# A change to a kernel

A Trainium2 kernel in Tile for eight cores. Each change is traced through the code before it is run; then its result is given, and at the end why.

## The inputs

From the reference program:

~~~python
D_MODEL = 1024
BATCH = 1
SEQ = 1024
DEPTH = 2
N_META = 16
BLOCK = 128
PAD = BLOCK - N_META
WINDOW = 128
ROPE_THETA = 10000.0
HEAD_DIM = 64
A_HEADS = 4
A_KV_HEADS = 2
A_WIDTH = A_HEADS * HEAD_DIM
B_HEADS = 4
B_QK_DIM = HEAD_DIM
B_V_DIM = 2 * HEAD_DIM
B_WIDTH = B_HEADS * B_V_DIM
C_HEADS = 4
C_DK = HEAD_DIM
C_DV = HEAD_DIM
C_WIDTH = C_HEADS * C_DV
C_CHUNK = 16
D_MIX = A_WIDTH + B_WIDTH + C_WIDTH
IN_SPLITS = (A_WIDTH, A_KV_HEADS * HEAD_DIM, A_KV_HEADS * HEAD_DIM, A_WIDTH,
             2 * B_HEADS * B_QK_DIM, 2 * B_HEADS * B_QK_DIM, B_WIDTH, B_WIDTH,
             C_HEADS * C_DK, C_WIDTH, C_HEADS * C_DK, C_HEADS * C_DK, C_WIDTH)
N_IN = sum(IN_SPLITS)
ALPHA = (2 * DEPTH) ** 0.25
BETA = (8 * DEPTH) ** -0.25
LN_EPS = 1e-5
RMS_EPS = 1e-6
NEG = -1e30
F_MIN = 1e-30
kernel_name = "hymba_style_bidir_hybrid_block"
_drawn_inputs = setup_float32
def setup_float32(seed: int = 0) -> dict:
    key = jax.random.key(0)
    ks = jax.random.split(key, 14)
    nrm = jax.random.normal
    return {
        "x": nrm(ks[0], (BATCH, SEQ, D_MODEL), jnp.float32),
        "meta": nrm(ks[1], (N_META, D_MODEL), jnp.float32),
        "emb_ln_g": 1.0 + 0.02 * nrm(ks[2], (D_MODEL,), jnp.float32),
        "emb_ln_b": 0.02 * nrm(ks[3], (D_MODEL,), jnp.float32),
        "w_in": nrm(ks[4], (DEPTH, D_MODEL, N_IN), jnp.float32) * D_MODEL ** -0.5,
        "w_out": nrm(ks[5], (DEPTH, D_MIX, D_MODEL), jnp.float32) * (D_MIX ** -0.5) * BETA,
        "a_sink": 0.5 * nrm(ks[6], (DEPTH, A_HEADS), jnp.float32),
        "b_lam": 0.1 * nrm(ks[7], (DEPTH, 4, B_QK_DIM), jnp.float32),
        "b_subln_w": 1.0 + 0.02 * nrm(ks[8], (DEPTH, B_WIDTH), jnp.float32),
        "c_lb_logits": 0.5 * nrm(ks[9], (DEPTH, C_HEADS * C_DK), jnp.float32),
        "c_norm_w": 1.0 + 0.02 * nrm(ks[10], (DEPTH, C_WIDTH), jnp.float32),
        "ln_g": 1.0 + 0.02 * nrm(ks[11], (DEPTH, D_MODEL), jnp.float32),
        "ln_b": 0.02 * nrm(ks[12], (DEPTH, D_MODEL), jnp.float32),
    }
def setup_float32(seed=0):
    import zlib
    import numpy as np
    out = dict(_drawn_inputs(seed))
    spreads = {}
    factors = {'meta': 3.306,
     'a_sink': 64.0,
     'b_subln_w': 23.769,
     'c_lb_logits': 6.551,
     'c_norm_w': 25.026}
    for name, (base, spread) in spreads.items():
        noise = np.random.default_rng([zlib.crc32(name.encode()), seed]).standard_normal(out[name].shape)
        drawn = base * np.exp(spread * noise) if base else spread * noise
        out[name] = __import__('jax').numpy.asarray(drawn.astype(out[name].dtype))
    for name, factor in factors.items():
        out[name] = (out[name] * factor).astype(out[name].dtype)
    return out
def setup_inputs():
    return {k: jnp.asarray(v).astype(jnp.bfloat16) for k, v in setup_float32(0).items()}
~~~

## The kernel

This version passes the check below. Parts that the changes do not touch are left out, as marked.

~~~python
import math
import numpy as np
import ml_dtypes
import concourse.bass as bass
from concourse import mybir
BF = mybir.dt.bfloat16
F32 = mybir.dt.float32
AF = mybir.ActivationFunctionType
ALU = mybir.AluOpType
AX = mybir.AxisListType
RG = [list(range(8))]
ET = mybir.EngineType
ORDERED = {ET.PE, ET.Activation, ET.DVE, ET.Pool, ET.SP}
D = 1024
NM = 16
# ... lines 16 to 26 left out
def _decay_sums(n):
# ... lines 28 to 30 left out
    for j in (1, 2, 3):
        out.append((u // 4 == s // 4) & (u > s) & (u % 4 <= j))
    for j in (1, 2, 3):
        out.append((u // 16 == s // 16) & (u > s) & ((u // 4) % 4 < j) & ((s // 4) % 4 < j))
    for m in (16, 32, 64):
        same = u // (2 * m) == s // (2 * m)
        second = (s // m) % 2 == 1
        out.append(same & np.where(second, (u // m % 2 == 1) & (u <= s), (u // m % 2 == 0) & (u > s)))
    return [o.astype(np.float32) for o in out]
def _constants():
# ... lines 41 to 54 left out
    swap = np.zeros((128, 128))
    swap[p ^ 32, p] = 1.0
# ... lines 57 to 69 left out
    ss = np.arange(128)[:, None]
    mi = ((ss // 4 == t // 4) & (ss <= t)).astype(np.float32)
    mm = ((ss // 16 == t // 16) & (ss // 4 < t // 4)).astype(np.float32)
    fl = lambda a: a[::-1, ::-1]
    mub = fl(((ss // 16 < t // 16)).astype(np.float32))
# ... lines 75 to 81 left out
    parts = [ident, swap, fw.reshape(128, -1), bw.reshape(128, -1), mfw.reshape(128, -1), mbw.reshape(128, -1),
             endf, endb, masks.reshape(128, -1), m16s.reshape(128, -1)]
    names = ["ident", "swap", "fw", "bw", "mfw", "mbw", "endf", "endb", "masks", "m16"]
# ... lines 85 to 118 left out
def kernel(tc, ins, outs):
    nc = tc.nc
    V, S, G, PE, SY = nc.vector, nc.scalar, nc.gpsimd, nc.tensor, nc.sync
# ... lines 122 to 127 left out
    with tc.sbuf_pool(name="const", bufs=1) as cp, tc.sbuf_pool(name="wts", bufs=1) as wp, \
            tc.sbuf_pool(name="act", bufs=1) as ap, tc.sbuf_pool(name="work", bufs=2) as kp, \
            tc.psum_pool(name="p2", bufs=2) as pp2, tc.psum_pool(name="p1", bufs=4) as pp1, \
            tc.manual_schedule(engines=ORDERED):
        def ps2(dt=F32):
            return pp2.tile([128, 1024], dt, name="ps2")
        def ps1():
            return pp1.tile([128, 512], F32, name="ps1")
# ... lines 136 to 151 left out
        S.dma_start(out=tab[:, 0:256], in_=dr["tab"][:, 0:256])
        def tb(n):
            o, w = off[n]
            return tab[:, o:o + w]
        ident = tb("ident")
# ... lines 157 to 204 left out
        class Exchange:
            def __init__(self, everies):
                self.cm = tc.collective(replica_groups=RG, shared_outs=[e[:] for e in everies], sems=len(everies))
                self.cc = self.cm.__enter__()
                self.left = list(zip(everies, self.cc.sems))
            def send(self, mine):
                every, sem = self.left.pop(0)
                inc = self.cc.remote_dma_broadcast_einops(every[:], mine[:], remote_sem=sem, repeat="R p f -> S p R f")
                self.cc.wait_inc(sem, inc, acquire=[every[:]])
                if not self.left:
                    self.cm.__exit__(None, None, None)
        every1s, every2s = [], []
        for l in range(2):
            every1s.append([ap.tile([128, 8, w], BF, name="every" + n_) for n_, w in (("K", 512), ("V", 512), ("A", 256))])
            every2s.append(ap.tile([128, 8, 260], BF, name="every2"))
        exchanges = [Exchange(every1s[0])]
        mone = cp.tile([128, 2], F32, name="mone")
        G.memset(mone[:], -1.0)
        def warm(p, n):
            for _ in range(n):
                PE.matmul(p[:, 0:512], zeros[:, 0:128], zeros[:], start=True, stop=True)
        warm(ps2(), 16)
# ... lines 227 to 257 left out
        def setup_small():
# ... lines 259 to 268 left out
        def setup_lb(step):
            if step == 0:
                V.tensor_tensor(lb1[:, 0, :], clb[:, 0, :], clb[:, 1, :], op=ALU.max)
            elif step == 1:
                for l in (1, 0):
                    G.tensor_tensor(lb1[:, l, :], clb[:, l, :], lb1[:, 0, :], op=ALU.subtract)
            elif step == 2:
                S.activation(lb1[:], lb1[:], AF.Exp)
            else:
                lbs = kp.tile([128, 256], F32, name="lbs", tag="f2", bufs=4)
                G.tensor_tensor(lbs[:], lb1[:, 0, :], lb1[:, 1, :], op=ALU.add)
                V.reciprocal(lbs[:], lbs[:])
                for l in range(2):
                    G.tensor_tensor(lb1[:, l, :], lb1[:, l, :], lbs[:], op=ALU.mult)
        def stats(src, n, tagp):
            st = kp.tile([128, 2, 6], F32, name="st" + tagp)
            for i in range(2):
                V.bn_stats(st[:n, i, :], src[:n, i * 512:(i + 1) * 512])
# ... lines 287 to 291 left out
        def layer_norm_out(dst, h):
# ... lines 293 to 297 left out
            for c in hs:
                V.scalar_tensor_tensor(dst[:, c], h[:, c], mv[:, 2:3], b[:, c], op0=ALU.mult, op1=ALU.add)
        def transpose_rows(dst, src, n, c0, k0, k1, on=None):
            p = pp1.tile([128, 8, 128], BF, name="ps1")
            for k in range(k0, k1):
                PE.transpose(p[:, k, 0:n], src[0:n, k * 128:(k + 1) * 128], ident[0:n, 0:n])
            if on is V:
                V.tensor_copy(dst[:, k0:k1, c0:c0 + n], p[:, k0:k1, 0:n])
            else:
                S.activation(dst[:, k0:k1, c0:c0 + n], p[:, k0:k1, 0:n], AF.Copy)
# ... lines 308 to 311 left out
        def norm_a(src, n, gb, tagp):
            mv = stats(src, n, tagp)
            hx = ap.tile([128, 8, n], BF, name="hT" + tagp)
            xh = kp.tile([n, D], BF, name="xh" + tagp, tag="hb" if n == 128 else "th", bufs=1)
            return dict(mv=mv, hx=hx, xh=xh, n=n, gb=gb, src=src)
        def norm_x(N):
            for i in range(2):
                c = slice(512 * i, 512 * i + 512)
                V.tensor_scalar(N["xh"][:, c], N["src"][:N["n"], c], N["mv"][:N["n"], 0:1], N["mv"][:N["n"], 2:3], op0=ALU.subtract, op1=ALU.mult)
        def norm_t(N):
            n, xh = N["n"], N["xh"]
            N["ps"] = []
            for i in range(2):
                p = pp1.tile([128, 4, 128], BF, name="ps1")
                N["ps"].append(p)
                for k in range(4):
                    PE.transpose(p[:, k, 0:n], xh[:, (4 * i + k) * 128:(4 * i + k + 1) * 128], ident[0:n, 0:n])
        def norm_e(N):
            hx, gb, ps, n = N["hx"], N["gb"], N.pop("ps"), N["n"]
# ... lines 331 to 336 left out
        def norm_rows(h, src, n, mv):
            nm = kp.tile([128, 1], F32, name="nmr")
            V.scalar_tensor_tensor(nm[:n], mv[:n, 0:1], -1.0, mv[:n, 2:3], op0=ALU.mult, op1=ALU.mult)
            S.activation(h[:n], src[:n], AF.Identity, scale=mv[:n, 2:3], bias=nm[:n])
# ... lines 341 to 347 left out
        sl = lambda a, w=128: slice(a, a + w)
        def behind(dma, ins_):
            tc.add_manual_dep(dma.ins, ins_.ins.name, sync, reason="behind the exchange")
        def proj_T(dst, W, cols, hx):
            for k in range(8):
                PE.matmul(dst, W[:, k, cols], hx[:, k, :], start=(k == 0), stop=(k == 7))
        def proj(dst, W, c0, w, hx):
            for k in range(8):
                PE.matmul(dst, hx[:, k, :], W[:, k, c0:c0 + w], start=(k == 0), stop=(k == 7))
        class Rope:
            def __init__(self, W, colss, hx, meta=False):
                n, w = len(colss), NM if meta else 128
                self.n, self.w, self.c0 = n, w, 128 if meta else 0
                tg = "m" if meta else ""
                p = ps1()
                pv = p[:, 0:n * w].rearrange("p (n t) -> p n t", n=n)
                for i, cs in enumerate(colss):
                    proj_T(pv[:, i, :], W, cs, hx)
# ... lines 366 to 375 stand in the diff
        def rms_rows(ss, n, nh, w, fac, c):
            G.tensor_scalar(ss, ss, fac / (w * c * c), 1e-6 / (c * c), op0=ALU.mult, op1=ALU.add)
            G.tensor_tensor(ss, ss, half[:n, 0:nh], op=ALU.pow)
        def layer(l, hT, W, mv, src, meta_in):
            last = l == 1
            Wk, Wc, Wq, Wg = W
            (everyK, everyV, everyA), every2 = every1s[l], every2s[l]
            cB, cC = 0.5 * (1.0 - lam_inits[l]), 0.25
            R = {}
            mineK = kp.tile([128, 512], BF, name="mineK", bufs=1)
            mineV = kp.tile([128, 512], BF, name="mineV", bufs=1)
            mineA = kp.tile([128, 256], BF, name="mineA", bufs=1)
            kmeta = kp.tile([128, 5, NM], BF, name="kmeta", bufs=1)
            vmeta = kp.tile([NM, 640], BF, name="vmeta", bufs=1)
            qTm = kp.tile([128, 6, NM], BF, name="qTm", bufs=1)
            qc = kp.tile([128, 2, TT], BF, name="qc", bufs=1)
            gt = kp.tile([128, D], BF, name="gt", bufs=1)
            gtm = kp.tile([NM, D], BF, name="gtm", bufs=1)
# ... lines 394 to 398 left out
            def put_k(i0):
                def put(t1, t2, n):
                    R["k"] = V.tensor_tensor(mk4[:, i0:i0 + n, :], t1[:, 0:n, :], t2[:, 0:n, :], op=ALU.add)
                return put
            def put_q(i0):
                def put(t1, t2, n):
# ... lines 405 to 407 left out
                return put
            def gates(n, hx, nd, tagp):
                w = 256 * nd
                pz = ps2()
# ... lines 412 to 415 left out
                if tagp == "o" and l:
                    S.preload_act_table_set("natural_log_exp_and_others")
# ... lines 418 to 433 left out
                else:
# ... lines 435 to 438 left out
                    for d in range(nd):
                        cs = slice(d * 256, d * 256 + 256)
                        G.tensor_tensor(kk[:n, cs], a[:n, cs], lb1[:n, 0, :], op=ALU.mult)
                        V.tensor_tensor(b[:n, cs], b[:n, cs], lb1[:n, 0, :], op=ALU.mult)
                        V.tensor_tensor(b[:n, cs], b[:n, cs], lb1[:n, 1, :], op=ALU.add)
# ... lines 444 to 452 left out
                pe = ps1()
                PE.matmul(pe[:n, 0:256], tb("endf")[0:n, 0:n], lf[:n, 0:256], start=True, stop=True)
                if nd == 2:
                    PE.matmul(pe[:n, 256:512], tb("endb")[0:n, 0:n], lf[:n, 256:512], start=True, stop=True)
# ... lines 457 to 461 left out
                pu = ps1()
                if tagp == "o":
# ... lines 464 to 466 left out
                    pl = ps1()
# ... lines 468 to 475 left out
                        V.tensor_copy(m2v[64 * q:64 * q + 64], puv[64 * q:64 * q + 64, :, 64 * q:64 * q + 64])
                    exchanges.pop().send(mine2)
                else:
                    for t in range(2):
                        PE.matmul(pu[:, t * 128:(t + 1) * 128], kh[:NM, t * 128:(t + 1) * 128], ic[:NM, t * 128:(t + 1) * 128], start=True, stop=True)
                    yield
                    um = R["um"] = kp.tile([128, 2, 64], BF, name="um", bufs=1)
                    puv = pu[:, 0:256].rearrange("p (t v) -> p t v", t=2)
                    for q in range(2):
                        V.tensor_copy(um[64 * q:64 * q + 64], puv[64 * q:64 * q + 64, :, 64 * q:64 * q + 64])
            def meta_values():
                p, p2 = ps1(), ps1()
                proj(p[:NM, :], Wk, 512, 512, R["hTm"])
                proj(p2[:NM, 0:128], Wk, 1152, 128, R["hTm"])
                S.activation(vmeta[:, 0:512], p[:NM, :], AF.Copy)
                S.activation(vmeta[:, 512:640], p2[:NM, 0:128], AF.Copy)
# ... lines 492 to 498 stand in the diff
                    G.tensor_copy(qmbd[r].rearrange("p (h x) -> p h x", h=4)[:, :, c * 16:c * 16 + 16], qTm[r, 0:4, :])
                    G.tensor_copy(qam[r, 2 * c:2 * c + 2, :], qTm[r, 4:6, :])
            def c_queries(hx, c0, w):
                pq = ps1()
                pqv = pq[:, 0:2 * w].rearrange("p (n t) -> p n t", n=2)
                for i in range(2):
                    proj_T(pqv[:, i, :], Wc, sl(i * 128), hx)
                th = kp.tile([128, D], BF, name="th", bufs=1)
                thq = th[:, 0:2 * w].rearrange("p (n t) -> p n t", n=2)
                S.activation(thq, pqv, AF.Tanh, scale=0.5)
                V.scalar_tensor_tensor(qc[:, :, c0:c0 + w], thq, 1.0, pqv, op0=ALU.add, op1=ALU.mult)
            def gates_proj(hx, n):
                p = R["gp", n] = ps2()
                for i in range(2):
                    proj(p[:n, i * 512:(i + 1) * 512], Wg, i * 512, 512, hx)
            def gates_tanh(g, n):
                p = R.pop(("gp", n))
                th = kp.tile([128, D], BF, name="th", bufs=1)
                for i in range(2):
                    cs = sl(i * 512, 512)
                    S.activation(th[:n, cs], p[:n, cs], AF.Tanh, scale=0.5)
                    V.scalar_tensor_tensor(g[:n, cs], th[:n, cs], 1.0, p[:n, cs], op0=ALU.add, op1=ALU.mult)
# ... lines 521 to 525 left out
            def b_meta_scores():
                pme = ps1()
                for i in range(8):
                    PE.matmul(pme[:, i * 16:i * 16 + 16], qz[:, i // 2, i % 2, :], kmeta[:, i // 2, :], start=True, stop=True)
                sme = R["sme"] = kp.tile([128, 8, NM], F32, name="sme", bufs=1)
                S.activation(sme[:].rearrange("p a b -> p (a b)"), pme[:, 0:128], AF.Copy)
                mxm = R["mxm"] = kp.tile([128, 8], F32, name="mxm", bufs=1)
                V.tensor_reduce(mxm[:], sme[:], axis=AX.X, op=ALU.max)
            def b_s(i):
                hh, c = i // 2, i % 2
                p = R["p", i] = ps2()
# ... lines 537 to 543 left out
            def b_exp(i):
                hh, c = i // 2, i % 2
                p, nb = R.pop(("p", i)), R.pop(("nb", i))
# ... lines 547 to 560 left out
            def b_t(hh):
                P, zz = R["P", hh]
                dg = R.pop(("dg", hh))
                po = R["po", hh] = ps1()
                pts = R["pT", hh] = [ps1(), ps1()]
                for g in range(2):
                    for k in range(4):
                        o, b = pts[g][:, k * 128:(k + 1) * 128], sl((4 * g + k) * 128)
                        PE.matmul(o, P[:, 0, b], ident, start=True, stop=False)
                        PE.matmul(o, P[:, 1, b], dg[:], start=False, stop=True)
                PE.matmul(po[:NM, 128:256], P[:, 0, 1024:1040], ident, start=True, stop=False)
                PE.matmul(po[:NM, 128:256], P[:, 1, 1024:1040], dg[:], start=False, stop=True)
            def b_te(hh, g):
# ... lines 574 to 580 left out
                else:
                    V.tensor_copy(av, pts[g][:])
                    V.tensor_copy(aT[:NM, 8, :], R["po", hh][:NM, 128:256])
            def b_av(hh):
                aT, po = R.pop(("aT", hh)), R["po", hh]
                R["zz", hh] = R.pop(("P", hh))[1]
                for k in range(8):
                    PE.matmul(po[:, 0:128], aT[:, k, :], everyV[:, k, hh * 128:hh * 128 + 128], start=(k == 0), stop=False)
                PE.matmul(po[:, 0:128], aT[:NM, 8, :], vBm[:, hh, :], start=False, stop=True)
            def b_sq(hh):
                po, zz = R["po", hh], R["zz", hh]
                sq = kp.tile([128, 128], BF, name="sq")
                S.activation(sq[:], po[:, 0:128], AF.Square, scale=zz[:, 6:7], accum_out=ss4[:, hh:hh + 1])
                S.activation(ob[:, hh, :], R.pop(("po", hh))[:, 0:128], AF.Copy)
# ... lines 595 to 601 left out
            def a_s(kv):
                p = R["pa", kv] = ps2()
# ... lines 604 to 616 left out
            def a_exp(kv):
                p, za = R.pop(("pa", kv)), R["za", kv]
# ... lines 619 to 627 left out
            def a_t(kv):
                PA = R.pop(("PA", kv))
                pT = pp1.tile([128, 8, 128], BF, name="ps1")
# ... lines 631 to 637 left out
            def a_av(kv):
                aT, za = R.pop(("aTa", kv)), R.pop(("za", kv))
                po = ps1()
                for j in range(2):
                    o = po[:, j * 64:j * 64 + 64]
# ... lines 643 to 645 left out
                for j in range(2):
                    cs = sl((2 * kv + j) * 64, 64)
                    V.scalar_tensor_tensor(y[:, cs], po[:, j * 64:j * 64 + 64], za[:, 3, j:j + 1], gt[:, cs], op0=ALU.mult, op1=ALU.mult)
            NT = T if last else TT
            def c_keys():
                kT = R["kT"] = kp.tile([128, 4, TT], BF, name="kT", bufs=1)
                R["EX"] = kp.tile([128, 4, NV, TT], BF, name="EX", bufs=1)
                pk = pp1.tile([128, 4, 256], BF, name="ps1")
                for t in range(4):
                    PE.transpose(pk[:, t, 0:128], R["kko"][:, t * 128:(t + 1) * 128], ident)
                    if not last:
                        PE.transpose(pk[:, t, 128:TT], R["kkm"][:NM, t * 128:(t + 1) * 128], ident[:NM, :NM])
                S.activation(kT[:, :, 0:NT], pk[:, :, 0:NT], AF.Copy)
            def c_sums(t):
                kT, EX, lf = R["kT"], R["EX"], R["lfo"]
                d = t // 2
                Tm = tb("fw" if d == 0 else "bw")
                ls = lf[:, t * 128:(t + 1) * 128]
                for v0, nv in ((0, 4), (4, 4), (8, 3)):
                    pa = ps1()
                    PE.matmul(pa[:, 0:nv * 128], ls, Tm[:, v0 * 128:(v0 + nv) * 128], start=True, stop=True)
                    if v0 == 8 and not last:
                        PE.matmul(pa[:, 384:512], R["lfm"][:NM, t * 128:(t + 1) * 128], tb("mfw" if d == 0 else "mbw")[:NM, :], start=True, stop=True)
                    S.activation(EX[:, t, v0:v0 + nv, 0:128], pa[:, 0:nv * 128].rearrange("p (v s) -> p v s", v=nv), AF.Exp)
                    if v0 == 8 and not last:
                        S.activation(EX[:, t, 0:8, 128:TT], pa[:, 384:512].rearrange("p (v s) -> p v s", v=8), AF.Exp)
            def c_scale(t, E1, E2):
                kT, EX = R["kT"], R["EX"]
                d = t // 2
                E1.tensor_tensor(EX[:, t, 2:8, 0:NT], EX[:, t, 2:8, 0:NT], kT[:, t:t + 1, 0:NT].broadcast_to([128, 6, NT]), op=ALU.mult)
                qv = qc[:, t % 2:t % 2 + 1, 0:NT]
                V.tensor_tensor(EX[:, t, 0:2, 0:NT], EX[:, t, 0:2, 0:NT], qv.broadcast_to([128, 2, NT]), op=ALU.mult)
                if t % 2:
                    for li, m in enumerate((16, 32, 64)):
                        for half_, f in ((1 - d, qc[:, :, 0:128]), (d, kT[:, t - 1:t + 1, 0:128])):
                            for b in range(64 // m):
                                lo = 2 * m * b + m * half_
                                e = EX[:, t - 1:t + 1, V_L + li, lo:lo + m]
                                E2.tensor_tensor(e, e, f[:, :, lo:lo + m], op=ALU.mult)
# ... lines 685 to 702 left out
            mkv = tb("masks").rearrange("p (m s) -> p m s", m=5)
            def c_scores():
                AT = R["AT"] = kp.tile([128, 3, 2, 4, 128], BF, name="AT", bufs=1)
                psi, psm = ps2(), ps2()
                siv = psi[:].rearrange("p (a t s) -> p a t s", a=2, t=4)
                smv = psm[:].rearrange("p (a t s) -> p a t s", a=2, t=4)
                small_scores(siv, smv, 0, 128)
                for i, sv in ((0, siv), (1, smv)):
                    for par in range(2):
                        V.tensor_tensor(AT[:, i, par].rearrange("p (d x) s -> p d x s", d=2), sv[:, par].rearrange("p (d x) s -> p d x s", d=2),
                                        mkv[:, 2 * i:2 * i + 2, :].unsqueeze(2).broadcast_to([128, 2, 2, 128]), op=ALU.mult)
            def c_upper():
                AT, EX = R["AT"], R["EX"]
                for par in range(2):
                    psu = ps1()
# ... lines 718 to 720 left out
                    for t in range(4):
                        d = t // 2
                        for li, m in enumerate((64, 32, 16)):
# ... lines 724 to 734 left out
            def c_meta_scores():
                psc = ps2()
# ... lines 737 to 739 left out
                V.tensor_tensor(ATm[:].rearrange("p a i t s -> p a (i t s)"), psc[:NM].rearrange("p (a x) -> p a x", a=2)[:, :, 0:128],
                                tb("m16")[:NM].unsqueeze(1).broadcast_to([NM, 2, 128]), op=ALU.mult)
            def c_weights():
# ... lines 743 to 749 left out
                for i, sh in enumerate((1, 2, 4)):
# ... lines 751 to 767 left out
            def c_products():
                WFe, WBe, um = R["WFe"], R["WBe"], R["um"]
                UA = every2[:, :, 0:256].rearrange("p r (t v) -> p r t v", t=4)
                XX = kp.tile([128, 17, 2, 64], BF, name="XX", tag="AT", bufs=1)
                Xf, Xb = R["Xf"], R["Xb"] = XX[:, 0:9], XX[:, 9:17]
                bc = lambda w, n: w.unsqueeze(3).broadcast_to([128, n, 2, 64])
                G.tensor_tensor(Xf[:, 0], um[:], WFe[:, 0, :].unsqueeze(2).broadcast_to([128, 2, 64]), op=ALU.mult)
                G.tensor_tensor(Xf[:, 1:9], UA[:, :, 0:2, :], bc(WFe[:, 1:9, :], 8), op=ALU.mult)
                G.tensor_tensor(Xb, UA[:, :, 2:4, :], bc(WBe[:, 0], 8), op=ALU.mult)
                if not last:
                    Xm = R["Xm"] = kp.tile([128, 8, 2, 64], BF, name="Xm", tag="aT", bufs=3)
                    G.tensor_tensor(Xm[:], UA[:, :, 2:4, :], bc(WBe[:, 1], 8), op=ALU.mult)
            def c_states():
                pst = ps1()
                sets = [("Xf", 9), ("Xb", 8)] + ([] if last else [("Xm", 8)])
                for i, (nm, n) in enumerate(sets):
                    X = R.pop(nm)
                    for j in range(n):
                        PE.matmul(pst[:, i * 128:i * 128 + 128], ident, X[:, j].rearrange("p t v -> p (t v)"), start=(j == 0), stop=(j == n - 1))
                nst = 2 * len(sets)
# ... lines 788 to 799 stand in the diff
            def c_values():
                AT, EX, ic = R["AT"], R["EX"], R["ico"]
                py = R["py"] = ps1()
                for pr in range(2):
                    o = py[:, pr * 128:(pr + 1) * 128]
                    PE.matmul(o, EX[:, pr, V_QF, 0:128], Sbd[:, pr, :], start=True, stop=False, skip_group_check=True)
                    PE.matmul(o, EX[:, 2 + pr, V_QF, 0:128], Sbd[:, 2 + pr, :], start=False, stop=False, skip_group_check=True)
                    for par in range(2):
                        hd = 2 * pr + par
                        oh = py[:, hd * 64:(hd + 1) * 64]
                        for t in (pr, 2 + pr):
                            for i in range(3):
                                PE.matmul(oh, AT[:, i, par, t, :], ic[:, hd * 64:(hd + 1) * 64], start=False, stop=(i == 2 and t > 1), skip_group_check=True)
            ym = kp.tile([NM, D], BF, name="ym", tag="hmb", bufs=1)
            def mb_s():
                p, pb = R["mp"] = ps2(), ps1()
# ... lines 816 to 821 left out
            def mb_sm():
                p, pb = R.pop("mp")
# ... lines 824 to 837 left out
            def mb_t():
                P, wsum = R.pop("mP"), R["wsum"]
                pT, pm = ps1(), ps1()
# ... lines 841 to 846 left out
            def mb_av():
                aT = R.pop("maT")
                pom = R["pom"] = ps1()
                for hh in range(4):
                    o = pom[:NM, hh * 128:(hh + 1) * 128]
                    for k in range(8):
                        PE.matmul(o, aT[:, k, hh * 16:hh * 16 + 16], everyV[:, k, hh * 128:hh * 128 + 128], start=(k == 0), stop=False)
                    PE.matmul(o, aT[:NM, 8, hh * 16:hh * 16 + 16], vBm[:, hh, :], start=False, stop=True)
            def mb_o():
                pom = R.pop("pom")
# ... lines 857 to 861 left out
                for hh in range(4):
                    cs = slice(256 + hh * 128, 384 + hh * 128)
                    V.scalar_tensor_tensor(ym[:, cs], pom[:NM, hh * 128:(hh + 1) * 128], ssm[:, hh:hh + 1], gtm[:, cs], op0=ALU.mult, op1=ALU.mult)
            def ma_s():
                pa = R["mpa"] = ps1()
# ... lines 867 to 870 left out
            def ma_sm():
                pa = R.pop("mpa")
# ... lines 873 to 884 left out
            def ma_t():
                Pa, dga = R.pop("mPa"), R.pop("dga")
                pt = ps1()
# ... lines 888 to 892 left out
            def ma_av():
                aTa = R.pop("maTa")
                pov = ps1()
                for hh in range(4):
                    kv = hh // 2
                    o = pov[:NM, hh * 64:(hh + 1) * 64]
                    PE.matmul(o, aTa[:, 0, hh * 16:hh * 16 + 16], everyA[:, 0, 128 + kv * 64:192 + kv * 64], start=True, stop=False)
                    PE.matmul(o, aTa[:NM, 1, hh * 16:hh * 16 + 16], vAm[:, kv, :], start=False, stop=True)
                V.tensor_tensor(ym[:, 0:256], pov[:NM, 0:256], gtm[:, 0:256], op=ALU.mult)
            def meta_c():
                EX, ATm, icm = R["EX"], R["ATm"], R["icm"]
                pym = R["pym"] = ps1()
                for pr in range(2):
                    o = pym[:NM, pr * 128:(pr + 1) * 128]
                    PE.matmul(o, EX[:, 2 + pr, V_QF, 128:TT], Sbd[:, 4 + pr, :], start=True, stop=False, skip_group_check=True)
                    for par in range(2):
                        hd = 2 * pr + par
                        oh = pym[:NM, hd * 64:(hd + 1) * 64]
                        for t in (pr, 2 + pr):
# ... lines 912 to 918 stand in the diff
                    PE.matmul(pom[:NM, :], yT[:, k, 128:TT], R["Wo"][:, k, i * 512:(i + 1) * 512], start=(k == 0), stop=(k == 7))
                return pom
            def meta_res(i, pom):
                V.scalar_tensor_tensor(hm[:, i * 512:(i + 1) * 512], hm[:, i * 512:(i + 1) * 512], ALPHA, pom[:NM, :], op0=ALU.mult, op1=ALU.add)
            k0 = Rope(Wk, [sl(0), sl(128)], hT)
            k1 = Rope(Wk, [sl(256), sl(384)], hT)
            k0.finish(put_k(0))
            k1.finish(put_k(2))
            ex = exchanges.pop()
            ex.send(mineK)
            p, p2 = ps1(), ps1()
            proj(p[:], Wk, 512, 512, hT)
            S.activation(mineV[:], p[:], AF.Copy)
            ex.send(mineV)
            kA = Rope(Wk, [sl(1024)], hT)
            proj(p2[:, 0:128], Wk, 1152, 128, hT)
            S.activation(mineA[:, 128:256], p2[:, 0:128], AF.Copy)
            kA.finish(lambda t1, t2, n: V.tensor_tensor(mineA[:, 0:128], t1[:, 0, :], t2[:, 0, :], op=ALU.add))
            ex.send(mineA)
            exchanges.append(Exchange([every2]))
# ... lines 939 to 948 stand in the diff
            def load_band():
                for b, r0 in ((0, (pid + 7) % 8), (2, (pid + 1) % 8)):
                    SY.dma_start(out=kbd[:, b, :], in_=everyA[:, bass.ds(r0, 1), 0:128].squeeze(1))
                    SY.dma_start(out=vbd[:, b, :], in_=everyA[:, bass.ds(r0, 1), 128:256].squeeze(1))
            def load_wo():
                Wo = R["Wo"] = wp.tile([128, 8, D], BF, name="Wo", tag="Wg")
                wv = ins["w_out"][l].rearrange("(k p) n -> p k n", p=128)
                for i in range(2):
                    SY.dma_start(out=Wo[:, :, i * 512:(i + 1) * 512], in_=wv[:, :, i * 512:(i + 1) * 512])
            def meta_keys(fin):
                if not fin:
                    R["mk"] = Rope(Wk, [sl(0), sl(128), sl(256), sl(384), sl(1024)], hTm, True)
                else:
# ... lines 962 to 972 stand in the diff
                        V.scalar_tensor_tensor(h[:, cs], h[:, cs], ALPHA, po[:], op0=ALU.mult, op1=ALU.add)
            go = gates(128, hT, 2, "o")
            gm = gates(NM, hTm, 1 if last else 2, "m")
            def adv(*gs):
                for g in gs:
                    next(g, None)
            def a_zt(kv):
                a_z(kv)
                a_t(kv)
            def scores(i):
                if i < 8:
                    b_s(i)
                elif i < 10:
                    a_s(i - 8)
            def attention(hooks):
                scores(0)
                on = lambda n: n if 0 <= n < 4 else None
                for i in range(12):
                    hh, odd = i // 2, i % 2
                    scores(i + 1)
                    if odd and on(hh - 2) is not None:
                        b_av(hh - 2)
                    if i < 8:
                        b_max(i)
                    elif i < 10:
                        a_max(i - 8)
                    if odd and on(hh - 1) is not None:
                        b_dg(hh - 1)
                        b_t(hh - 1)
                    if i < 8:
                        b_exp(i)
                    elif i < 10:
                        a_exp(i - 8)
                    if odd:
                        if on(hh - 2) is not None:
                            b_sq(hh - 2)
                    else:
                        if on(hh - 1) is not None:
                            b_z(hh - 1)
                        if on(hh - 2) is not None:
                            b_te(hh - 2, 0)
                            b_te(hh - 2, 1)
                    for f in hooks.get(i, ()):
                        f()
                b_norm()
            if not last:
# ... lines 1019 to 1023 left out
                Wg = load_wg(0)
                SY.dma_start(out=tab[:, 256:ends], in_=dr["tab"][:, 256:ends])
                SY.dma_start(out=tab[:, ends + 256:], in_=dr["tab"][:, ends + 256:])
                load_meta_small()
                norm_t(hTm_norm)
                norm_e(hTm_norm)
                wq = ps2()
                warm(wq, 6)
                q0 = Rope(Wq, [sl(0), sl(128), sl(256)], hT)
                q1 = Rope(Wq, [sl(384), sl(512), sl(640)], hT)
                meta_keys(False)
                norm_rows(h, src, 128, mv)
                q0.finish(put_q(0))
                meta_keys(True)
                q1.finish(put_q(3))
                b_meta_scores()
# ... lines 1040 to 1046 stand in the diff
                gain_rows(hm, NM, lng_in)
                adv(gm)
                gates_proj(hT, 128)
                adv(go, go, go)
                adv(gm)
                ma_s()
                mb_s()
                adv(go, go)
                setup_lb(1)
                adv(gm, gm, gm)
                adv(gm, gm)
                mb_sm()
                ma_sm()
                mb_z()
                c_keys()
                c_sums(0)
                mb_t()
                ma_t()
                c_weights()
                S.preload_act_table_set("exp_and_others")
                gates_tanh(gt, 128)
                c_weights_exp()
                c_queries(hT, 0, 128)
                c_queries(hTm, 128, NM)
                Wc_n = load_wc(1)
                c_sums(1)
                c_products()
# ... lines 1074 to 1100 stand in the diff
                adv(go)
                adv(go)
                q0.finish(put_q(0))
                q1.finish(put_q(3))
                adv(go)
                adv(go)
                norm_t(hTm_norm)
                norm_e(hTm_norm)
                meta_keys(False)
                adv(gm)
# ... lines 1111 to 1161 stand in the diff
                exchanges.pop().send(hb2)
                allo = R["allo"]
                SY.dma_start(out=out[0].rearrange("(r p) d -> p r d", p=128), in_=allo[:])
            else:
                R_prev["lng"] = load_ln(ins["ln_g"][0:1], ins["ln_b"][0:1])
# ... lines 1167 to 1176 stand in the diff
                    meta_res(1, pm[1])
                    Nm = norm_a(hm, NM, gb, "m")
                    norm_x(Nm)
                    return Nm
                layer(1, N["hx"], [Wk_n, Wc_n, Wq_n, None], N["mv"], h, meta_end)
        R_prev = {}
        lngs = []
        N0 = norm_a(xt, 128, gb, "o")
        norm_x(N0)
        norm_t(N0)
        norm_e(N0)
        Nm0 = norm_a(mt, NM, gb, "m")
        norm_x(Nm0)
        layer(0, N0["hx"], [Wk, None, Wq, None], N0["mv"], xt, Nm0)
~~~

## The check

Each version is built for the chip and then run in the instruction-level simulator with its race detector on. The run must end, and the outputs must be finite and agree with the reference within bounds. A version can fail by a data race, a semaphore race, a deadlock, NaN or inf, wrong values, a read of memory that it has not written, or a refusal by the build. The simulator fills memory that was never written with NaN and refuses most reads of bytes that still belong to an earlier tile. Tile gives a tile its slot at its first write; tiles of one tag take their slots in the order in which the code first writes them, while other ready work may be reordered; a deadlock over slots is found when the kernel is built.

## Change 1, to the kernel above

~~~diff
--- before.py
+++ after.py
@@ -366,10 +366,15 @@
                 self.xs, self.t1, self.t2 = [kp.tile([128, 6 if meta else 3, w], BF, name=nm + tg) for nm in ("ropex", "ropet", "ropeu")]
                 S.activation(self.xs[:, 0:n, :], pv, AF.Copy)
             def finish(self, put):
+                self.swap()
+                self.join(put)
+            def swap(self):
+                n, w = self.n, self.w
+                self.p2 = ps1()
+                PE.matmul(self.p2[:, 0:n * w], tb("swap"), self.xs[:, 0:n, :].rearrange("p n t -> p (n t)"), start=True, stop=True)
+            def join(self, put):
                 n, w, c0, xs, t1, t2 = self.n, self.w, self.c0, self.xs, self.t1, self.t2
-                p2 = ps1()
-                p2v = p2[:, 0:n * w].rearrange("p (n t) -> p n t", n=n)
-                PE.matmul(p2[:, 0:n * w], tb("swap"), xs[:, 0:n, :].rearrange("p n t -> p (n t)"), start=True, stop=True)
+                p2v = self.p2[:, 0:n * w].rearrange("p (n t) -> p n t", n=n)
                 V.tensor_tensor(t2[:, 0:n, :], xs[:, 0:n, :], rope[:, 0:1, c0:c0 + w].broadcast_to([128, n, w]), op=ALU.mult)
                 V.tensor_tensor(t1[:, 0:n, :], p2v, rope[:, 1:2, c0:c0 + w].broadcast_to([128, n, w]), op=ALU.mult)
                 put(t1, t2, n)
@@ -492,7 +497,7 @@
             def meta_queries():
                 R["mq6"] = Rope(Wq, [sl(128 * i) for i in range(6)], R["hTm"], True)
             def meta_queries_end():
-                R.pop("mq6").finish(
+                R.pop("mq6").join(
                     lambda t1, t2, n: V.tensor_tensor(qTm[:], t1[:], t2[:], op=ALU.add))
                 for c in range(2):
                     r = slice(64 * c, 64 * c + 64)
@@ -788,12 +793,17 @@
                 pstv = pst[:, 0:nst * 64].rearrange("p (t v) -> p t v", v=64)
                 V.tensor_copy(Sbd[0:64, 0:nst, 0:64], pstv[0:64])
                 S.activation(Sbd[64:128, 0:nst, 64:128], pstv[64:128], AF.Copy)
-            def c_out(dst, src, gate, n, tagp):
+            def c_out(*a):
+                c_out_sums(*a)
+                c_out_rows(*a)
+            def c_out_sums(dst, src, gate, n, tagp):
                 sq = kp.tile([128, 4, 64], F32, name="f2t", tag="f2", bufs=4)
                 S.activation(sq[:n].rearrange("p h v -> p (h v)"), src, AF.Square)
-                ss = kp.tile([128, 4], F32, name="ssc" + tagp, bufs=1)
+                ss = R["ssc", tagp] = kp.tile([128, 4], F32, name="ssc" + tagp, bufs=1)
                 V.tensor_reduce(ss[:n], sq[:n], axis=AX.X, op=ALU.add)
                 rms_rows(ss[:n], n, 4, 64, 0.25, cC)
+            def c_out_rows(dst, src, gate, n, tagp):
+                ss = R["ssc", tagp]
                 for i in range(4):
                     V.scalar_tensor_tensor(dst[:, i * 64:(i + 1) * 64], src[:, i * 64:(i + 1) * 64], ss[:n, i:i + 1],
                                            gate[:, i * 64:(i + 1) * 64], op0=ALU.mult, op1=ALU.mult)
@@ -912,7 +922,8 @@
                             for i in range(2):
                                 PE.matmul(oh, ATm[:, par, i, t, :], icm[:NM, hd * 64:(hd + 1) * 64], start=False, stop=(i == 1 and t > 1), skip_group_check=True)
             def meta_c_out():
-                c_out(ym[:, 768:1024], R.pop("pym")[:NM, 0:256], gtm[:, 768:1024], NM, "m")
+                R["cm"] = ym[:, 768:1024], R.pop("pym")[:NM, 0:256], gtm[:, 768:1024], NM, "m"
+                c_out_sums(*R["cm"])
             def meta_proj(i):
                 pom = ps1()
                 for k in range(8):
@@ -939,10 +950,10 @@
             kbd = R["kbd"] = kp.tile([128, 3, 128], BF, name="kbd", bufs=1)
             vbd = R["vbd"] = kp.tile([128, 3, 128], BF, name="vbd", bufs=1)
             sk8 = R["sk8"] = kp.tile([128, 4], F32, name="sk8", bufs=1)
+            hTm_norm = meta_in() if last else meta_in
             if last:
                 q0 = Rope(Wq, [sl(0), sl(128), sl(256)], hT)
                 q1 = Rope(Wq, [sl(384), sl(512), sl(640)], hT)
-            hTm_norm = meta_in() if last else meta_in
             hTm = R["hTm"] = hTm_norm["hx"]
             sent = G.tensor_copy(kbd[:, 1, :], mineA[:, 0:128])
             G.tensor_copy(vbd[:, 1, :], mineA[:, 128:256])
@@ -962,11 +973,11 @@
                     R.pop("mk").finish(lambda t1, t2, n: V.tensor_tensor(kmeta[:], t1[:, 0:5, :], t2[:, 0:5, :], op=ALU.add))
             def sinks():
                 G.tensor_scalar(sk8[:], sinkt[:, 4 * l:4 * l + 4], 8.0, None, op0=ALU.mult)
-            def project_out(part):
-                if not part:
+            def project_out(part, *halves):
+                if "out" not in R:
                     R["out"] = [ps1(), ps1()]
-                for i, po in enumerate(R["out"]):
-                    cs = sl(i * 512, 512)
+                for i in halves:
+                    po, cs = R["out"][i], sl(i * 512, 512)
                     for k in (range(6, 8) if part else range(6)):
                         PE.matmul(po[:], yT[:, k, 0:128], R["Wo"][:, k, cs], start=(k == 0), stop=(k == 7))
                     if part:
@@ -1040,7 +1051,7 @@
                 norm_rows(hm, mt, NM, hTm_norm["mv"])
                 lng_in = load_ln(ins["emb_ln_g"].unsqueeze(0), ins["emb_ln_b"].unsqueeze(0))
                 S.preload_act_table_set("natural_log_exp_and_others")
-                attention({0: [meta_values, setup_small], 2: [lambda: setup_lb(0)], 3: [meta_queries], 5: [meta_queries_end], 6: [sinks], 9: [lambda: adv(go)],
+                attention({0: [meta_values, setup_small], 1: [meta_queries], 2: [lambda: setup_lb(0), lambda: R["mq6"].swap()], 3: [meta_queries_end], 6: [sinks], 9: [lambda: adv(go)],
                            10: [lambda: adv(go), lambda: a_zt(0)], 11: [lambda: adv(gm), lambda: adv(go), lambda: a_zt(1)]})
                 Wk_n, Wq_n = load_wk(1), load_wq(1)
                 gain_rows(h, 128, lng_in)
@@ -1074,27 +1085,30 @@
                 a_av(0)
                 a_av(1)
                 c_scale(0, V, V)
+                c_sums(2)
+                c_scale(1, V, V)
+                c_sums(3)
+                mb_av()
                 gates_proj(hTm, NM)
-                c_sums(2)
-                mb_av()
-                c_scale(1, V, V)
+                c_scale(2, V, V)
                 b_gate(0)
                 b_gate(1)
+                c_scale(3, V, V)
                 gates_tanh(gtm, NM)
+                ma_av()
+                exchanges.append(Exchange(every1s[1]))
                 setup_lb(2)
                 load_wo()
-                ma_av()
-                exchanges.append(Exchange(every1s[1]))
-                c_sums(3)
-                c_scale(2, V, V)
                 c_states()
                 transpose_rows(yT, y, 128, 0, 0, 6)
+                c_scores()
                 mb_o()
-                c_scale(3, V, V)
-                c_scores()
                 c_upper()
                 c_meta_scores()
-                project_out(0)
+                project_out(0, 0)
+                c_values()
+                meta_c()
+                project_out(0, 1)
                 setup_lb(3)
             else:
                 Wg = load_wg(1)
@@ -1111,51 +1125,51 @@
                 adv(gm)
                 adv(go)
                 meta_keys(True)
+                b_meta_scores()
                 adv(go)
-                b_meta_scores()
+                meta_values()
                 adv(gm)
                 adv(gm)
                 norm_rows(h, src, 128, mv)
                 gain_rows(h, 128, R_prev["lng"])
                 load_band()
-                attention({0: [lambda: adv(go, go), lambda: adv(gm, gm)], 1: [lambda: adv(go, go), meta_values],
-                           6: [sinks], 9: [lambda: S.preload_act_table_set("exp_and_others"), c_weights], 10: [lambda: a_zt(0)], 11: [lambda: a_zt(1)]})
+                attention({0: [lambda: adv(go), lambda: adv(gm)], 1: [lambda: adv(go), lambda: adv(gm)], 2: [lambda: adv(go)], 3: [lambda: adv(go)],
+                           6: [sinks], 7: [lambda: S.preload_act_table_set("exp_and_others")],
+                           9: [c_weights], 10: [lambda: a_zt(0)], 11: [lambda: a_zt(1)]})
                 R["allo"] = wp.tile([128, 8, D], BF, name="allo", tag="Wk")
                 exchanges.append(Exchange([R["allo"]]))
                 c_weights_exp()
+                adv(gm, gm)
                 c_queries(hT, 0, 128)
                 c_keys()
                 c_sums(0)
                 adv(gm, gm)
+                c_sums(1)
+                c_scale(0, V, V)
                 gates_proj(hT, 128)
-                c_scale(0, V, V)
-                adv(gm)
-                c_sums(1)
-                adv(gm)
+                c_products()
                 c_scale(1, V, V)
+                c_sums(2)
                 gates_tanh(gt, 128)
                 load_wo()
                 lngs.append(load_ln(ins["ln_g"][1:2], ins["ln_b"][1:2]))
-                c_products()
-                c_sums(2)
+                c_sums(3)
+                c_scale(2, V, V)
                 a_av(0)
                 a_av(1)
                 b_gate(0)
                 b_gate(1)
-                c_scale(2, V, V)
-                c_sums(3)
+                c_scale(3, V, V)
                 c_states()
                 transpose_rows(yT, y, 128, 0, 0, 6)
-                c_scale(3, V, V)
                 c_scores()
                 c_upper()
-                project_out(0)
-            c_values()
-            if not last:
-                meta_c()
+                project_out(0, 0)
+                c_values()
+                project_out(0, 1)
             c_out(y[:, 768:1024], R["py"][:, 0:256], gt[:, 768:1024], 128, "c")
             transpose_rows(yT, y, 128, 0, 6, 8)
-            project_out(1)
+            project_out(1, 0, 1)
             if last:
                 hb2 = kp.tile([128, D], BF, name="hbn", tag="hb", bufs=1)
                 layer_norm_out(hb2, h)
@@ -1167,10 +1181,12 @@
                 gb = gb_columns(load_gb(ins["ln_g"][0], ins["ln_b"][0]))
                 N = norm_a(h, 128, gb, "o")
                 norm_x(N)
+                meta_c_out()
+                warm(ps2(), 8)
                 norm_t(N)
                 norm_e(N)
+                c_out_rows(*R["cm"])
                 def meta_end():
-                    meta_c_out()
                     transpose_rows(yT, ym, NM, 128, 0, 8)
                     pm = [meta_proj(0), meta_proj(1)]
                     meta_res(0, pm[0])
~~~

### Trace

1. The hunks, in order.
 - Rope: `finish` becomes `swap` (PE, one `ps1`) plus `join` (V). The PSUM tile is kept in `self.p2`.
 - `meta_queries_end` calls `join` instead of `finish`.
 - `c_out` is split into `c_out_sums` and `c_out_rows`. The statistic is kept under `R["ssc", tagp]`.
 - `meta_c_out` runs the sums only and stores its operands in `R["cm"]`.
 - `meta_in()` now comes before the layer-1 Ropes `q0` and `q1`.
 - `project_out` takes halves, with `R["out"]` made once.
 - Layer 0 hooks: `meta_queries` at 1, swap at 2, join at 3.
 - Layer 0 tail: `c_sums`, `c_scale`, `mb_av`, `ma_av`, `load_wo`, the next Exchange, `c_scores`, `mb_o`, `c_values` and `meta_c` are reordered.
 - Layer 1: `b_meta_scores`, `meta_values` and the generator advances move; the table preload goes to hook 7; the tail is reordered.
 - End of layer 0: `meta_c_out()`, `warm(ps2(), 8)` and `c_out_rows` are added, and `meta_end` loses its call.

2. Split Rope. Is `self.p2` written before `join` on every path? `finish` calls `swap` then `join`, so k0, k1, kA, q0, q1 and mk keep their order. For mq6, hook 1 builds `R["mq6"]`, hook 2 calls `R["mq6"].swap()`, and hook 3 pops it and calls `join`. The matmul reads `xs`, which S wrote at hook 1; its width is 6*16 = 96 fp32 columns, inside one bank. Every byte is written under that name first.

3. Slots of `ps1` (4 bufs) around that held tile. At i=3, `b_t(0)` writes `po` and two `pts`, three tiles, before hook 3 reads `self.p2`. That is 3 + 1 = 4. At i=4 `b_te(0, ...)` frees the two `pts`. At i=5 `b_t(1)` adds three to `po` of head 0: again 4, and the query tile is gone by then. The pool holds them.

4. The consumers of `qTm` are `qmbd` and `qam`, written in the same `meta_queries_end`. `mb_s` and `ma_s` come after attention. Moving the writer earlier leaves that order alone.

5. Split `project_out`. Does the held `R["out"]` starve the pool? In layer 0 the first writes run in this order: `out[0]` in `project_out(0, 0)`, `py` in `c_values`, `pym` in `meta_c`, `out[1]` in `project_out(0, 1)`. That makes four live. Next comes `transpose_rows(yT, y, 128, 0, 6, 8)`, the fifth. It needs `py`, whose last readers are in `c_out`: S Square and V `scalar_tensor_tensor`. These precede it in code and need no later PE work; the transpose itself needs `y` from them. So `py` frees and the transpose goes on. `project_out(1, 0, 1)` then accumulates k = 6, 7 and V reads both halves.

6. Must the fifth tile take the oldest slot, that of `out[0]`, which would be a cycle? In the earlier passing order (`out` pair, `py`, `pym`, transpose) the oldest slot was also an `out` tile that waited for this transpose, so an order-of-age rule would have stopped that version. The slot comes from whichever tile is free, and the question falls.

7. Accumulation: `out[0]` gets k = 0..5 with start at k = 0, then other tiles are written in their own banks, then k = 6, 7. Each `ps1` is a whole 2 KiB bank, and the Trainium skill's PSUM page states that first_mm clears bits only in the written bank and quadrants. The partial sums survive.

8. `pym` lifetime. It is now released by `c_out_rows(*R["cm"])` after `norm_e(N)`. Between, `norm_t(N)` writes two `ps1`: 1 + 2 = 3. `warm` writes a `ps2` whose two slots have no pending late reader: the `c_scores` and `c_meta_scores` tiles are read on V earlier. `R["cm"]` and `R["ssc", "m"]` belong to layer 0's `R`; the call sits in that same layer. `meta_end` then transposes the whole of `ym`: columns 0:256 from `ma_av`, 256:768 from `mb_o`, 768:1024 from `c_out_rows`. All are written.

9. Gate operands. `ma_av` and `mb_o` read `gtm`; `gates_tanh(gtm, NM)` precedes both in the new order. `gates_proj(hTm, NM)` precedes the tanh and reads `Wg`; `load_wo`, which reuses tag `Wg`, comes after. `mb_av` holds `pom` from its new place until `mb_o`; in between, `pov`, `pst` and one transpose tile are written and read in turn, so no shortage arises.

10. `c_scale` order. `c_scale(t)` needs the `EX` of `c_sums(t)`, and for odd t also t-1. Layer 0: sums 2, scale 1, sums 3, then scale 2, scale 3. Layer 1: sums 1, scale 0, scale 1, sums 2, sums 3, scale 2, scale 3. `c_scores`, `c_upper` and `c_values` follow all of them. `XX` and `AT` share a tag: `c_states` reads `XX` before `c_scores` writes `AT` in both layers.

11. `meta_in()` ahead of q0 and q1. It uses one transpose tile and two `meta_proj` tiles, read on S and V straight after. `xh` under tag `th` is written there and read by `norm_t`; the next printed `th` writer, `c_queries`, is much later. `R["Wo"]` of layer 0 is read before `load_wg(1)` is issued.

12. Generator counts in layer 1. Old gm in the printed lines: 2 + 2 + 2 (hook 0) + 2 + 1 + 1 = 10. New: 2 + 2 + 1 + 1 + 2 + 2 = 10. Old go after the four printed ones: 2 + 2 + 2 = 6; new 2 + 1 + 1 + 1 + 1 = 6. Both have the same total before `c_weights`, and `um` is ready before `c_products`. The send of `mine2` ends by hook 3, before `Exchange([R["allo"]])` opens.

13. Do go's `ps1` tiles at hooks 2 and 3 meet `b_t(0)`? The placing of the yields among lines 457 to 475 is left out. If `pu` and `pl` are written at hook 2 and read at hook 3, `b_t(0)` wants a fifth slot on PE; the readers on V at hook 3 come before `b_te(0)` and need nothing from `b_t(0)`, so PE merely waits. If both were written and read at hook 3, then 3 + 2 tiles would contend, and the result would hang on unseen lines. The meta branch shows matmul, `yield`, copy, which fits the first case.

14. `meta_values` before attention reads `Wk` and `R["hTm"]`, set by `norm_e(hTm_norm)`; `allo`, which takes tag `Wk`, is written after attention. `b_meta_scores` follows `meta_keys(True)` and `q1.finish`. The preload at hook 7 comes after the last go stage; S work between it and hook 9 in the printed lines is Copy and Square, plus `b_exp`, whose lines are left out.

15. Weighing: no printed line gives a read before a write, an open slot cycle or a lost sum. The riskiest access is `py`, `pym` and both `out` tiles filling all four `ps1` slots when the last transpose asks for one; `c_out` on `py`, issued before it, closes it. The leftover doubt is go at hook 3. A pass is forecast.

Verdict before the run: it passes the check (chance of passing: 80 in 100).

### Result

The version passed the check.

## Why change 1 passed

A near version read memory that it had not written, or went out of bounds:

~~~text
concourse.bass_interp.WorkerFailure: Worker process crashed during simulation: 1 (exit code 1), 2 (exit code 1), 3 (exit code 1), 4 (exit code 1), 5 (exit code 1), 6 (exit code 1), 7 (exit code 1), 8 (exit code 1)
Worker 1 raised RuntimeError: Attempt to read data for sbuf tensor gtm_248 (id: 60) accessed memory that's uninitialized
(The other workers' errors are in this exception's `raised`, and on stderr.)
~~~

From that version to this one:

~~~diff
--- before.py
+++ after.py
@@ -1094,8 +1094,8 @@
                 b_gate(0)
                 b_gate(1)
+                c_scale(3, V, V)
+                gates_tanh(gtm, NM)
                 ma_av()
                 exchanges.append(Exchange(every1s[1]))
-                c_scale(3, V, V)
-                gates_tanh(gtm, NM)
                 setup_lb(2)
                 load_wo()
~~~

The change moves `ma_av` up among the layer-0 tail calls. Its last instruction on V reads `gtm[:, 0:256]` as an operand: `V.tensor_tensor(ym[:, 0:256], pov[:NM, 0:256], gtm[:, 0:256], op=ALU.mult)`. The printed writer is `gates_tanh(gtm, NM)`, whose `V.scalar_tensor_tensor(g[:n, cs], ...)` fills columns 0 to 511 and then 512 to 1023.

In this version `gates_tanh(gtm, NM)` stands directly before `ma_av()`. The later readers, `mb_o` and `c_out_rows(*R["cm"])`, follow as well; `meta_c_out` now only stores the `gtm` slice, since `c_out_sums` does not read its gate. `gates_proj(hTm, NM)` still precedes the tanh, and `load_wo()`, which takes tag `Wg`, still follows that projection.

The near version called `ma_av()` first and `gates_tanh(gtm, NM)` three calls later. The multiply then had no earlier write of `gtm` to depend on. The message names the tensor, `gtm_248`, and says the memory was uninitialized; the reading instruction is the multiply in `ma_av`, the only reader of `gtm` whose order against `gates_tanh(gtm, NM)` differs between the two versions. `c_scale(3, V, V)` moved too, but it touches `EX`, `qc` and `kT`, not `gtm`.

The deciding rule: dependencies follow the order in which the code writes accesses, so a read placed before the only write is never made to wait. This comes from the code and the message.

On a chip. No chip run of this version is shown, and a pass in the simulator leaves that open.

The trace in hindsight. Step 9 decided it: `gates_tanh(gtm, NM)` "precedes both in the new order", exactly the order that the near version lacked.

Step 14 is false where it lists S work after hook 7 as including "plus `b_exp`": `b_exp(7)` runs before the hooks of i = 7, and i = 8 and 9 call `a_exp(0)` and `a_exp(1)`.

Recounted and right: 96 columns in step 2, the four `ps1` tiles in steps 3 and 5, and the 10 and 6 advances in step 12.

Step 6's "whichever tile is free" guessed at the builder; step 13 rested on left-out yields, while step 12 needed only the equal totals of the earlier passing version. The pass settles for this build the slot doubt of step 5 and the hook 3 doubt of step 13.

To carry over. When calls in a hand-ordered tail are moved, list every operand of each moved call, gates included, and check that the call writing that single-buffered tile still stands earlier in the code.
